# A change to a kernel

A Trainium2 kernel in raw Bass. Each change is traced through the code before it is run; then its result is given, and at the end why.

## The inputs

From the reference program:

~~~python
D_MODEL = 1024
BATCH = 1
SEQ = 256
DEPTH = 2
DEC_BATCH = 8
DEC_SEQ = 4
PAST_LEN = 256
PAGE_SIZE = 128
HEAD_DIM = 64
H_A = 8
H_B = 8
KV_B = 2
G_B = H_B // KV_B
H_IDX = 8
D_IDX = 64
MOBA_BLOCK = 256
MOBA_TOPK = 3
DSA_TOPK = 256
NUM_BUCKETS = 32
MAX_DISTANCE = 128
D_CONV = D_MODEL
CONV_W = 3
N_GROUPS = 4
EXPERTS_PER_GROUP = 8
N_EXPERTS = N_GROUPS * EXPERTS_PER_GROUP
EXPERT_TOPK = 2
D_EXPERT = D_MODEL // 2
EXPERT_ROWS = 128
MOBA_Q_CHUNK = 32
DSA_Q_CHUNK = 128
LN_EPS = 1e-5
N_ATTN_LAYERS = (DEPTH + 1) // 2
N_CONV_LAYERS = DEPTH // 2
ATTN_COLS = (H_A * HEAD_DIM, H_A * HEAD_DIM, H_A * HEAD_DIM,
             H_B * HEAD_DIM, KV_B * HEAD_DIM, KV_B * HEAD_DIM,
             H_IDX * D_IDX, D_IDX, H_IDX)
ATTN_SPLITS = tuple(int(s) for s in np.cumsum(ATTN_COLS)[:-1])
ATTN_IN = sum(ATTN_COLS)
ATTN_OUT = (H_A + H_B) * HEAD_DIM
kernel_name = 'hybrid_moba_dsa_shortconv_hmoe_step'
F32 = jnp.float32
~~~

The reference program's inputs, by name, type and shape:

~~~text
x_prompt: float32 [1, 256, 1024]
x_sample: float32 [8, 4, 1024]
cache_k_a: float32 [1, 20, 128, 8, 64]
cache_v_a: float32 [1, 20, 128, 8, 64]
cache_k_b: float32 [1, 20, 128, 2, 64]
cache_v_b: float32 [1, 20, 128, 2, 64]
cache_k_idx: float32 [1, 20, 128, 64]
state_conv: float32 [1, 8, 2, 1024]
page_table: int32 [8, 2]
rel_bias: float32 [32, 16]
w_attn_in: float32 [1, 1024, 2888]
w_attn_out: float32 [1, 1024, 1024]
w_conv_in: float32 [1, 1024, 3072]
conv_w: float32 [1, 3, 1024]
w_conv_out: float32 [1, 1024, 1024]
w_router_group: float32 [2, 1024, 4]
b_router_group: float32 [2, 4]
w_router_expert: float32 [2, 1024, 32]
b_router_expert: float32 [2, 32]
w_exp_gate: float32 [2, 32, 1024, 512]
w_exp_up: float32 [2, 32, 1024, 512]
w_exp_down: float32 [2, 32, 512, 1024]
ln_g: float32 [2, 2, 1024]
ln_b: float32 [2, 2, 1024]
~~~

## The kernel

This version passes the check below. Parts that the changes do not touch are left out, as marked.

~~~python
import math
from contextlib import ExitStack
import numpy as np
import concourse.bass as bass
from concourse import mybir
F32 = mybir.dt.float32
I32 = mybir.dt.int32
U32 = mybir.dt.uint32
ALU = mybir.AluOpType
ACT = mybir.ActivationFunctionType
AX = mybir.AxisListType
D = 1024
DC = D // 128
SEQ = 256
DEC_B, DEC_T = 8, 4
# ... lines 16 to 21 stand in the diff
PAST, PAGE = 256, 128
N_PAGES = PAST // PAGE
NK_S = PAST + DEC_T
HD, HA, HB, KVB, HI = 64, 8, 8, 2, 8
# ... lines 26 to 33 left out
NEG, TAKEN = -1e30, -3e38
ATTN_IN = 2888
NE, NG, EPG, FE = 32, 4, 8, 512
FC = FE // 128
CAP = 64
PASSES = -(-NTOK // CAP)
SLOTS = PASSES * NE * CAP
# ... lines 41 to 82 left out
def build(nc, t, stage=99):
    with ExitStack() as ctx:
        build_in(nc, t, ctx, stage)
def build_in(nc, t, ctx, stage):
    def sem(name):
        return ctx.enter_context(nc.semaphore(name))
    TOTAL = 53200
    mem = ctx.enter_context(nc.sbuf_tensor("mem", [128, TOTAL], F32))
    def region(lo, hi):
        at = [lo]
        def take(*dims):
# ... lines 94 to 96 left out
            assert at[0] <= hi, (lo, hi, at[0])
# ... lines 98 to 100 left out
                a = a.rearrange("p (" + " ".join(names) + ") -> p " + " ".join(names), **sizes)
            return a
# ... lines 103 to 109 stand in the diff
    XT = common(DC, NTOK)
    LNP = common(2, D)
    WR = common(DEPTH, DC, NG + NE)
    RBI = common(DEPTH, NG + NE)
    SLOTI, SLOTM, TOKI, IDXI, IDXC, FLAG = common(6), common(6), common(3), common(NE // 2), common(4), common(2)
# ... lines 115 to 122 stand in the diff
    WG = [s[:, 0:4096].rearrange("p (c f) -> p c f", c=DC) for s in slots]
    WU = [s[:, 4096:8192].rearrange("p (c f) -> p c f", c=DC) for s in slots]
    WD = [s[:, 8192:12288].rearrange("p (c n) -> p c n", c=FC) for s in slots]
    slot0 = region(S0, S0 + SLOT)
    WOUT, V, KTOK = slot0(DC, D), slot0(3, 648), slot0(3, 704)
# ... lines 128 to 130 left out
    QKVT, BM = att_rest(19, NTOK), att_rest(17, 256)
    PB, COMB = att_rest(5, 256), att_rest(4, 256)
    YT = XT
# ... lines 134 to 146 left out
    MX, SUM, RIN = work(32), work(32), work(32)
# ... lines 148 to 154 left out
    YG = region(WORK, S0)(4, D)
    WC = [slots[2 * (k // 3)][:, 4096 * (k % 3):4096 * (k % 3 + 1)].rearrange("p (c n) -> p c n", c=DC) for k in range(6)]
    WCO = region(S0 + SLOT, TOTAL)(DC, D)
    ULT = region(S0 + SLOT + 8192, TOTAL)(D)
    cv = region(WORK, S0)
    ZT, UB, HSB, CB = cv(DC, NTOK), cv(2, SEQ + 2 + DEC_B * 6), cv(2, NTOK), cv(2, NTOK)
    behind_yg = region(WORK + 4 * D, S0)
    SCW, SCT, UL = behind_yg(D), behind_yg(DC, 19), behind_yg(DC, 18)
    bank = [ctx.enter_context(nc.psum_tensor(f"bank{i}", [128, 512], F32)) for i in range(8)]
    table_d = nc.dram_tensor("bias_table", [128, 17, TABLE_W], F32).ap()
    xrows_d = [nc.dram_tensor(f"x_rows{i}", [NTOK, D], F32).ap() for i in range(DEPTH)]
# ... lines 166 to 168 left out
    ld_const, ld_x, ld_small, ld_rb, ld_ln, ld_pt, ld_wout = (sem("ld_" + n) for n in ("const", "x", "small", "rb", "ln", "pt", "wout"))
    ld_win = [sem(f"ld_win{k}") for k in range(3)]
    st_rows, st_out, st_tab, ld_bias, ld_state = (sem(n) for n in ("st_rows", "st_out", "st_tab", "ld_bias", "ld_state"))
    act_own, dve_own, pool_own = sem("act_own"), sem("dve_own"), sem("pool_own")
    rb_zero, rb_set, tab_psum, tab_sb = (sem(n) for n in ("rb_zero", "rb_set", "tab_psum", "tab_sb"))
    xT_psum, xT_evac, proj_psum, proj_evac = (sem(n) for n in ("xT_psum", "xT_evac", "proj_psum", "proj_evac"))
# ... lines 175 to 185 left out
    op_psum, op_added, ln_stat, ln_rstd, ln_done = (sem(n) for n in ("op_psum", "op_added", "ln_stat", "ln_rstd", "ln_done"))
    ro_psum, ro_top, ro_exp, ro_hot, ro_rank, ro_slot = (sem("ro_" + n) for n in ("psum", "top", "exp", "hot", "rank", "slot"))
    st_x, zero_set, st_zero, scattered, ld_tok, tok_f, tok_T, tok_idx = (
        sem(n) for n in ("st_x", "zero_set", "st_zero", "scattered", "ld_tok", "tok_f", "tok_T", "tok_idx"))
# ... lines 190 to 196 left out
    ygath = [sem(f"ygath{k}") for k in range(4)]
    y_used, pe_passed, pool_passed = sem("y_used"), sem("pe_passed"), sem("pool_passed")
    ld_wc = [sem(f"ld_wc{k}") for k in range(2)]
    cv_in_T, cv_in, cv_psum, cv_h, cv_u, cv_z, cv_lT, cv_lsb = (
# ... lines 201 to 204 left out
        def link(ins):
            n[0] += 1
            ins.then_inc(own, 1)
            eng.wait_ge(own, n[0])
        return link
    def wait(eng, s, value):
        if isinstance(value, int) and value <= 0:
            return
        eng.wait_ge(s, value)
# ... lines 214 to 219 left out
        before = sum(1 for e in range(layer * NE) if slot_of(0, e) == slot_of(layer, u))
# ... lines 221 to 224 left out
        before = layer * sum(1 for q in range(NE // 2) if q % 3 == v % 3)
        return 16 * (before + i + 1)
    def ygath_count(layer, j):
        return 16 * (layer * (2 if j % 4 < 2 else 1) + j // 4 + 1)
    AHEAD, NP, NSB = 3, 5, 4
    S_BANKS = (0, 1, 6, 7)
    tiled = "(t p) n -> p t n"
# ... lines 232 to 235 left out
    def _(sp):
# ... lines 237 to 241 left out
        for k, (lo, n) in enumerate(W_BLOCKS):
# ... lines 243 to 268 left out
        for caches, buf, ld in ((k_caches, KRAW, ld_k), (v_caches, VRAW, ld_v)):
# ... lines 270 to 283 left out
        def load_expert(layer, i, u, free=None):
            e, k = number(i, u), slot_of(layer, u)
            if free is not None:
                wait(sp, gu_psum, free)
            sp.dma_start(WG[k], t["w_exp_gate"][layer, e].rearrange("(p c) f -> p c f", c=DC)).then_inc(ld_wg[k], 16)
            sp.dma_start(WU[k], t["w_exp_up"][layer, e].rearrange("(p c) f -> p c f", c=DC)).then_inc(ld_wu[k], 16)
            if free is not None:
                wait(sp, dn_psum, free)
            sp.dma_start(WD[k], t["w_exp_down"][layer, e].rearrange("(c p) n -> p c n", p=128)).then_inc(ld_wd[k], 16)
# ... lines 293 to 301 stand in the diff
            with sp.Fori(1, NE // 6) as i:
                for u in range(6):
# ... lines 304 to 329 left out
        def load_conv(half):
            for part in range(3):
                lo = part * D + half * 512
# ... lines 333 to 339 left out
        sp.wait_ge(ln_done, 6)
        load_ln(2)
        sp.dma_start(WCO, t["w_conv_out"][0].rearrange("(c p) n -> p c n", p=128)).then_inc(ld_wout, 16)
# ... lines 343 to 346 left out
        sp.wait_ge(cv_lsb, 1)
        sp.dma_start(t["new_conv_prompt"].rearrange("l b t d -> (l b t) d"), ULT[0:2, :]).then_inc(st_out, 16)
        sp.dma_start(t["new_conv_sample"].rearrange("l b t d -> (l b t) d"), ULT[2:18, :]).then_inc(st_out, 16)
# ... lines 350 to 359 stand in the diff
        nc.gpsimd.memset(ZERO.bitcast(I32), NTOK).then_inc(zero_set, 1)
        nc.gpsimd.memset(NEGH, -0.5).then_inc(zero_set, 1)
        pool.wait_ge(zero_set, 2)
        for layer in range(DEPTH):
            pool.dma_start(slot_tok_d[layer].rearrange("(p n) o -> p (n o)", p=128), ZERO.bitcast(I32)).then_inc(st_zero, 16)
        pool.wait_ge(proj_evac, len(PROJ))
        for u in range(2 * HB):
# ... lines 367 to 371 left out
            wait(pool, att_scored, 2 * HA + u - 3)
            nc.gpsimd.tensor_tensor(COMB[:, u % 4, 0:n], BM[:, h, 256 - n:256] if qt == 0 else BM[:, h, 0:n],
                                    SELM[:, qt, 0:n], ALU.add).then_inc(comb_ready, 1)
        for b in range(DEC_B):
            lo = SEQ + DEC_T * b
            wait(pool, smp_S, b - 1)
            nc.gpsimd.tensor_copy(KTB[b % 2][:, 0:4, PAST:NK_S], QKVT[:, KA:KA + 4, lo:lo + DEC_T])
            nc.gpsimd.tensor_copy(KTB[b % 2][:, 4, PAST:NK_S], QKVT[:, KB, lo:lo + DEC_T])
# ... lines 380 to 393 stand in the diff
                pool.wait_ge(zero_set, 3)
            for i, (_, n) in enumerate(TILES):
                for k in range(2):
                    pool.indirect_dma_start(
                        out=slot_tok_d[layer], out_offset=bass.IndirectOffsetOnAxis(ap=SLOTI[0:n, 2 * i + k:2 * i + k + 1].bitcast(I32), axis=0),
                        in_=TOKI[0:n, i:i + 1].bitcast(I32), in_offset=None).then_inc(scattered, 16)
            pool.wait_ge(scattered, 96 * (layer + 1))
# ... lines 401 to 407 stand in the diff
                wait(pool, xg_T, base // 2 + q - 2)
                nc.gpsimd.tensor_copy(IDXC[0:2 * CAP, v:v + 1].bitcast(I32), IDXI[0:2 * CAP, bass.ds(q, 1)].bitcast(I32)).then_inc(idx_cur, 1)
                pool.wait_ge(idx_cur, base // 2 + q + 1)
                pool.sem_inc(pool_passed, 1)
                pool.indirect_dma_start(
                    out=XG[0:2 * CAP, v, :], out_offset=None, in_=xrows_d[layer],
                    in_offset=bass.IndirectOffsetOnAxis(ap=IDXC[0:2 * CAP, v:v + 1].bitcast(I32), axis=0),
                    bounds_check=NTOK - 1, oob_is_err=False).then_inc(gath[v], 16)
# ... lines 416 to 424 left out
            with pool.If(full > 0):
                with pool.Fori(1, PASSES) as r:
                    with pool.Fori(0, NE) as e:
                        n = (r - 1) * NE + e
                        pool.wait_ge(s["T"], n)
                        pool.dma_start(IDXC[0:CAP, 0:1].bitcast(I32), slot_tok_d[layer][bass.ds((r * NE + e) * CAP, CAP)]).then_inc(s["tok"], 16)
                        pool.wait_ge(s["tok"], 16 * (n + 1))
                        pool.sem_inc(pool_passed, 1)
                        pool.indirect_dma_start(
                            out=XG[0:CAP, 0, :], out_offset=None, in_=xrows_d[layer],
                            in_offset=bass.IndirectOffsetOnAxis(ap=IDXC[0:CAP, 0:1].bitcast(I32), axis=0),
                            bounds_check=NTOK - 1, oob_is_err=False).then_inc(s["gath"], 16)
                pool.wait_ge(s["st"], 16 * n_more)
            with pool.Else():
                pool.nop()
# ... lines 440 to 459 stand in the diff
        if stage < 6:
            return
        experts(0)
        if stage < 8:
            return
        rstd(2)
        experts(1)
    @block.scalar
    def _(act):
        link = linker(act, act_own)
        def copy(out, in_):
            return nc.scalar.copy(out, in_)
# ... lines 472 to 476 left out
        for i in range(DEPTH):
            act.dma_start(WR[:, i, :, 0:NG], t["w_router_group"][i].rearrange("(c p) n -> p c n", p=128)).then_inc(ld_small, 16)
            act.dma_start(WR[:, i, :, NG:NG + NE], t["w_router_expert"][i].rearrange("(c p) n -> p c n", p=128)).then_inc(ld_small, 16)
            act.dma_start(RBI[:, i, 0:NG], t["b_router_group"][i].partition_broadcast(128)).then_inc(ld_small, 16)
            act.dma_start(RBI[:, i, NG:NG + NE], t["b_router_expert"][i].partition_broadcast(128)).then_inc(ld_small, 16)
        def load_biases():
            act.wait_ge(st_tab, 16)
            def skew(offset, dims):
                return bass.AP(tensor=table_d.tensor, offset=offset, ap=dims)
            pitch = 17 * TABLE_W
            act.dma_start(BM, skew(DIST0 - 128, [[pitch - 1, 128], [TABLE_W, 17], [1, 256]])).then_inc(ld_bias, 16)
            for q in range(4):
                for g in range(2):
# ... lines 490 to 499 stand in the diff
        act.dma_start(table_d.rearrange("p h n -> h p n"), TAB[0:17, :].unsqueeze(1).to_broadcast([17, 128, TABLE_W])).then_inc(st_tab, 16)
        evac_xT(0)
        for g, (_, _, n, chunk, tile, col) in enumerate(PROJ):
# ... lines 503 to 506 left out
            if chunk is None:
                rows = TILES[tile][1]
                copy(V[0:rows, tile, col:col + n], src[0:rows, 0:n]).then_inc(proj_evac, 1)
# ... lines 510 to 523 left out
        def exps(u):
            n = 128 * (u % 2 + 1)
            act.wait_ge(att_scored, u + 1)
            nc.scalar.activation(PB[:, u % NP, 0:n], PB[:, u % NP, 0:n], ACT.Exp, bias=MX[:, u:u + 1], scale=-1.0,
                                 accum_out=SUM[:, u:u + 1]).then_inc(att_exp, 1)
# ... lines 529 to 557 left out
        for j in range(4):
            act.wait_ge(smp_scored, j + 1)
            nc.scalar.activation(PS4[:, j, :], PS4[:, j, :], ACT.Exp, bias=SMX[:, j:j + 1],
                                 accum_out=SSUM[:, j:j + 1]).then_inc(smp_exp, 1)
        for j in range(4):
            act.wait_ge(smp_T, j + 1)
            copy(PT[:, j, :, :], bank[j % 4][:, 0:384].rearrange("p (a b) -> p a b", b=128)).then_inc(smp_Tevac, 1)
        act.wait_ge(smp_yT, 1)
        copy(YT[:, :, SEQ:NTOK], bank[0][:, 0:DC * NS].rearrange("p (c n) -> p c n", c=DC)).then_inc(smp_y, 1)
        if stage < 6:
# ... lines 568 to 580 stand in the diff
            def gathered(i, v):
                Q = base // 2 + 3 * i + v
                act.wait_ge(xg_T, Q + 1)
                wait(act, gu_psum, 2 * Q - 4)
                for half in range(2):
                    last = copy(XGT[v][:, 4 * half:4 * half + 4, :],
# ... lines 587 to 617 left out
            with act.If(full > 0):
                with act.Fori(1, PASSES) as r:
                    with act.Fori(0, NE) as e:
                        n = (r - 1) * NE + e
                        act.wait_ge(s["T"], n + 1)
                        copy(XGT[0][:, :, 0:CAP], bank[0][:, 0:DC * CAP].rearrange("p (c n) -> p c n", c=DC)).then_inc(s["Tevac"], 1)
# ... lines 624 to 627 left out
                        copy(YO[0:2 * CAP, 0, :], bank[6][0:2 * CAP, :]).then_inc(s["y"], 1)
                        act.wait_ge(s["y"], n + 1)
                        store(n * CAP, ymore_d[layer], YO[0:2 * CAP, 0, :], s["st"])
# ... lines 631 to 637 stand in the diff
        act.dma_start(SCW[0:16, :], t["state_conv"].rearrange("l b w d -> (l b w) d")).then_inc(ld_state, 16)
        act.dma_start(SCW[16:19, :], t["conv_w"][0]).then_inc(ld_state, 16)
        evac_xT(2)
        act.wait_ge(cv_in_T, 1)
        copy(SCT, bank[6][:, 0:DC * 19].rearrange("p (c n) -> p c n", c=DC)).then_inc(cv_in, 1)
        for j in range(DC):
            k = j % 2
            act.wait_ge(cv_psum, 3 * j + 1)
            wait(act, cv_u, j - 1)
            copy(HSB[:, k, :], bank[3 * k][:, 0:NTOK]).then_inc(cv_h, 1)
# ... lines 648 to 654 stand in the diff
        link = linker(dve, dve_own)
        V_ = nc.vector
        V_.memset(RB[0:33, :], 0.0).then_inc(rb_set, 1)
        dve.wait_ge(rb_set, 1)
        V_.memset(RB[32:33, :], NEG).then_inc(rb_zero, 1)
        for g in range(6):
# ... lines 661 to 663 left out
            lo, cols = (0, 512) if part == 0 else (512, 192)
            V_.tensor_copy(KTOK[0:n, i, lo:lo + cols], bank[g % 4][0:n, 0:cols]).then_inc(ktok_evac, 1)
# ... lines 666 to 686 left out
        def score(u):
# ... lines 688 to 691 left out
            if h < HA:
                bias = BM[:, h, 128:256] if qt == 0 else BM[:, h, :]
            else:
                dve.wait_ge(comb_ready, u - 2 * HA + 1)
                bias = COMB[:, u % 4, 0:n]
# ... lines 697 to 745 left out
        for j in range(4):
# ... lines 747 to 750 left out
            V_.tensor_tensor(PN[:, j, :].rearrange("p (b q) -> p b q", b=DEC_B),
                             PS4[:, j, PAST:NK_S].unsqueeze(1).to_broadcast([128, DEC_B, DEC_T]),
                             NEW[:, 32 * g:32 * g + 32].rearrange("p (b q) -> p b q", b=DEC_B), ALU.mult).then_inc(smp_p, 1)
        mask = HM.unsqueeze(2).to_broadcast([128, 8, HD])
        for g in range(2):
            dve.wait_ge(smp_O, g + 1)
            V_.tensor_tensor(OM[:, 0, g, :].rearrange("p (h d) -> p h d", h=HA),
                             bank[4 + g][:, :].rearrange("p (h d) -> p h d", h=HA), mask, ALU.mult)
            for kv in range(KVB):
                heads = slice(HB // KVB * kv, HB // KVB * (kv + 1))
                last = V_.tensor_tensor(OM[:, 1, g, :].rearrange("p (h d) -> p h d", h=HB)[:, heads, :],
                                        bank[6 + g][:, HD * kv:HD * kv + HD].unsqueeze(1).to_broadcast([128, HB // KVB, HD]),
                                        mask[:, heads, :], ALU.mult)
# ... lines 764 to 839 stand in the diff
            V_.tensor_copy(IDXI[0:2 * CAP, :].bitcast(I32), bank[6][0:2 * CAP, 0:NE // 2]).then_inc(tok_idx, 1)
        def experts(layer):
            base = NE * layer
            def hidden(i, u):
# ... lines 844 to 846 left out
                V_.tensor_tensor(h, h, bank[2 + k][CAP:2 * CAP, :], ALU.mult).then_inc(h_done, 1)
                dve.wait_ge(ht_T, E + 1)
                wait(dve, dn_psum, E - 1)
# ... lines 850 to 859 left out
            with dve.If(full > 0):
                with dve.Fori(1, PASSES) as r:
                    with dve.Fori(0, NE) as e:
                        n = (r - 1) * NE + e
                        dve.wait_ge(s["silu"], n + 1)
                        V_.tensor_tensor(HID[CAP:2 * CAP, 0, :], HID[CAP:2 * CAP, 0, :], bank[2][CAP:2 * CAP, :], ALU.mult).then_inc(s["h"], 1)
                        dve.wait_ge(s["hT"], n + 1)
                        V_.tensor_copy(HT[:, 0, :, :], bank[4][:, 0:FC * CAP].rearrange("p (f n) -> p f n", f=FC)).then_inc(s["hTe"], 1)
# ... lines 868 to 885 stand in the diff
        experts(0)
        if stage < 8:
# ... lines 888 to 890 left out
        dve.wait_ge(cv_in, 1)
        for j in range(DC):
# ... lines 893 to 900 left out
            V_.tensor_tensor(us[:, :, 2:6], HSB[:, k, SEQ:NTOK].rearrange("p (b q) -> p b q", b=DEC_B),
                             gate_c[:, SEQ:NTOK].rearrange("p (b q) -> p b q", b=DEC_B), ALU.mult).then_inc(cv_u, 1)
            dve.wait_ge(cv_u, j + 1)
            w = [SCT[:, j, 16 + i:17 + i] for i in range(3)]
            V_.tensor_copy(UL[:, j, 0:2], up[:, SEQ:SEQ + 2])
            V_.tensor_copy(UL[:, j, 2:18].rearrange("p (b w) -> p b w", b=DEC_B), us[:, :, 4:6])
            link(V_.tensor_scalar(cp, up[:, 0:SEQ], w[0], None, ALU.mult))
            link(V_.tensor_scalar(cs, us[:, :, 0:4], w[0], None, ALU.mult))
            for i in (1, 2):
# ... lines 910 to 916 stand in the diff
    def _(pe):
        mm = nc.tensor.matmul
        def tr(out, in_, n):
            return nc.tensor.transpose(out, in_, ID[0:n, 0:n] if n is not None else ID[CAP:2 * CAP, CAP:2 * CAP])
# ... lines 921 to 935 stand in the diff
                pe.wait_ge(ld_win[load % 3], 16 * (load // 3 + 1))
            wait(pe, proj_evac, g - 3)
            w = WIN[load % 3][:, :, lo:lo + n]
            out = bank[4 + g % 4]
            for c in range(DC):
                if chunk is None:
                    tok, rows = TILES[tile]
# ... lines 943 to 983 left out
        def values(u):
# ... lines 985 to 988 left out
            col = 64 * h if h < HA else 512 + 64 * ((h - HA) // (HB // KVB))
# ... lines 990 to 1009 left out
        for b in range(DEC_B):
# ... lines 1011 to 1027 left out
            rows = slice(32 * (b % 4), 32 * (b % 4) + 32)
# ... lines 1029 to 1047 left out
        for g in range(2):
            pe.wait_ge(ld_v[g], 16 * 4 * 4)
            for mixer, (lo, n) in enumerate(((0, 512), (512, 128))):
                for kt in range(3):
                    for r in range(4):
                        b, rows = 4 * g + r, slice(32 * r, 32 * r + 32)
# ... lines 1054 to 1058 left out
        for c in range(DC):
            for g in range(2):
                last = mm(bank[0][:, NS * c:NS * c + NS], OM[:, c // 4, g, 128 * (c % 4):128 * (c % 4) + 128],
                          PAT[:, 32 * g:32 * g + 32], start=g == 0, stop=g == 1)
# ... lines 1063 to 1100 stand in the diff
        def experts(layer):
            base = NE * layer
# ... lines 1103 to 1179 left out
                pe.wait_ge(s["st"], 16 * n_more)
            with pe.Else():
# ... lines 1182 to 1201 stand in the diff
                pe.wait_ge(ld_wc[half], 48)
            wait(pe, cv_z, j - 1)
            for part in range(3):
                w = WC[3 * half + part]
# ... lines 1206 to 1210 left out
        pe.wait_ge(cv_in, 1)
        for c in range(DC):
# ... lines 1213 to 1220 stand in the diff
        "w_router_expert", "b_router_expert", "w_exp_gate", "w_exp_up", "w_exp_down", "ln_g", "ln_b"]
_OUTS = [("y_prompt", (1, SEQ, D)), ("y_sample", (DEC_B, DEC_T, D)),
         ("new_k_a_prompt", (1, 1, SEQ, HA, HD)), ("new_v_a_prompt", (1, 1, SEQ, HA, HD)),
         ("new_k_b_prompt", (1, 1, SEQ, KVB, HD)), ("new_v_b_prompt", (1, 1, SEQ, KVB, HD)),
         ("new_k_idx_prompt", (1, 1, SEQ, HD)), ("new_conv_prompt", (1, 1, 2, D)),
# ... lines 1226 to 1243 left out
~~~

## The check

Each version is built for the chip and then run in the instruction-level simulator with its race detector on. The run must end, and the outputs must be finite and agree with the reference within bounds. A version can fail by a data race, a semaphore race, a deadlock, NaN or inf, wrong values, a read of memory that it has not written, or a refusal by the build. The simulator fills memory that was never written with NaN and refuses most reads of bytes that still belong to an earlier tile.

## Change 1, to the kernel above

~~~diff
--- before.py
+++ after.py
@@ -16,6 +16,7 @@
 NS = DEC_B * DEC_T
 NTOK = SEQ + NS
 TILES = [(0, 128), (128, 128), (256, NS)]
+STEPS = (2, 0, 1)
 DEPTH = 2
 ALPHA = (2 * DEPTH) ** 0.25
 EPS = 1e-5
@@ -103,7 +104,7 @@
         return take
     SLOT = 3 * DC * FE
     S0 = TOTAL - 3 * SLOT
-    WORK = 9350
+    WORK = 9390
     common = region(0, WORK)
     CST = common(C_STAY)
     X = common(3, D)
@@ -115,8 +116,9 @@
     ZERO = common(SLOTS // 128)
     NEGH, L8, GT, GATE, EF, RK, QQ, SLOTF = common(1), common(8), common(6), common(6), common(6), common(6), common(6), common(6)
     TOP8, GIX, EIX, GSUM, RR, DEN = common(8), common(8), common(8), common(3), common(3), common(3)
-    HOT, HOTK, LG, PEN, RANKT, TKI, TKF = common(3, NE), common(6, NE), common(NG + NE), common(NG), common(NE), common(2 * CAP), common(2 * CAP)
+    HOT, HOTK, LG, PEN, RANKT, TKI, TKF = common(3, NE), common(6, NE), common(NG + NE), common(NG), common(2, NE), common(2 * CAP), common(2 * CAP)
     STATS, MV, VE, RSTD = common(12), common(3, 2), common(3), common(3)
+    XT_BANKS, LG_BANKS, RK_BANKS = (5, 6), (4, 0, 2), (7, 1, 3)
     ID, TRI, ONE = CST[:, C_ID:C_ID + 128], CST[:, C_TRI:C_TRI + 128], CST[:, C_ONE:C_ONE + 128]
     IOTA = CST[:, C_IOTA:C_IOTA + NE]
     slots = [mem[:, S0 + k * SLOT:S0 + (k + 1) * SLOT] for k in range(3)]
@@ -293,9 +295,10 @@
         def experts(layer):
             base = NE * layer
             load_expert(layer, 0, 2)
-            sp.wait_ge(ln_done, 6 * layer + 3)
-            sp.dma_start(xrows_d[layer][0:SEQ].rearrange(tiled, p=128), X[:, 0:2, :]).then_inc(st_x, 16)
-            sp.dma_start(xrows_d[layer][SEQ:NTOK], X[0:NS, 2, :]).then_inc(st_x, 16)
+            for j, i in enumerate(STEPS):
+                lo, n = TILES[i]
+                sp.wait_ge(ln_done, 6 * layer + j + 1)
+                sp.dma_start(xrows_d[layer][lo:lo + n], X[0:n, i, :]).then_inc(st_x, 16)
             load_ln(2 * layer + 1)
             for u in (3, 4, 5):
                 load_expert(layer, 0, u, base + u - 2)
@@ -350,10 +353,12 @@
         sp.wait_ge(st_out, 32)
         sp.wait_ge(op_psum, 6)
         experts(1)
-        sp.wait_ge(ln_done, 12)
-        sp.dma_start(t["y_prompt"][0].rearrange("(t p) d -> p t d", p=128), X[:, 0:2, :]).then_inc(st_out, 16)
-        sp.dma_start(t["y_sample"].rearrange("b t d -> (b t) d"), X[0:NS, 2, :]).then_inc(st_out, 16)
-        sp.wait_ge(st_out, 64)
+        for j, i in enumerate(STEPS):
+            lo, n = TILES[i]
+            sp.wait_ge(ln_done, 9 + j + 1)
+            out = t["y_prompt"][0, lo:lo + n] if n == 128 else t["y_sample"].rearrange("b t d -> (b t) d")
+            sp.dma_start(out, X[0:n, i, :]).then_inc(st_out, 16)
+        sp.wait_ge(st_out, 80)
     @block.gpsimd
     def _(pool):
         link = linker(pool, pool_own)
@@ -380,14 +385,14 @@
             nc.gpsimd.tensor_copy(KTB[b % 2][0:64, 5, PAST:NK_S], QKVT[0:64, KI, lo:lo + DEC_T]).then_inc(k_new, 1)
         if stage < 5:
             return
-        def rstd(k, tiles=range(3)):
-            for i in tiles:
+        def rstd(k):
+            for j, i in enumerate(STEPS):
                 n = TILES[i][1]
-                pool.wait_ge(ln_stat, 3 * k + i + 1)
+                pool.wait_ge(ln_stat, 3 * k + j + 1)
                 nc.gpsimd.tensor_tensor(RSTD[0:n, i:i + 1], VE[0:n, i:i + 1], NEGH[0:n], ALU.pow).then_inc(ln_rstd, 1)
         def experts(layer):
             base = NE * layer
-            pool.wait_ge(ro_slot, 2 * layer + 2)
+            pool.wait_ge(ro_slot, 2 * layer + 1)
             pool.wait_ge(st_zero, 16 * DEPTH)
             if layer == 0:
                 nc.gpsimd.iota(TOKI.bitcast(I32), pattern=[[128, 3]], base=0, channel_multiplier=1).then_inc(zero_set, 1)
@@ -401,7 +406,7 @@
             pool.dma_start(TKI[0:NE // 2, :].bitcast(I32), slot_tok_d[layer][0:NE * CAP].rearrange("(e j) o -> e (j o)", e=NE // 2)).then_inc(ld_tok, 16)
             nc.gpsimd.memset(XG, 0.0).then_inc(xg_zero, 1)
             pool.wait_ge(tok_idx, layer + 1)
-            pool.wait_ge(st_x, 32 * (layer + 1))
+            pool.wait_ge(st_x, 48 * (layer + 1))
             pool.wait_ge(xg_zero, layer + 1)
             def gather(i, v):
                 q = 3 * i + v
@@ -440,20 +445,21 @@
             for k in range(2):
                 pool.wait_ge(st_y[k], 16 * (NE // 2) * (layer + 1))
             for j in range(6):
-                n = TILES[j // 2][1]
+                i = STEPS[j // 2]
+                n, col = TILES[i][1], 2 * i + j % 2
                 if j >= 4:
                     pool.wait_ge(y_used, 6 * layer + j - 3)
                 with pool.If(full > 0):
                     pool.indirect_dma_start(
                         out=YG[0:n, j % 4, :], out_offset=None, in_=ymore_d[layer],
-                        in_offset=bass.IndirectOffsetOnAxis(ap=SLOTM[0:n, j:j + 1].bitcast(I32), axis=0),
+                        in_offset=bass.IndirectOffsetOnAxis(ap=SLOTM[0:n, col:col + 1].bitcast(I32), axis=0),
                         bounds_check=SLOTS - NE * CAP - 1, oob_is_err=False).then_inc(s["more"], 16)
                     pool.wait_ge(s["more"], 16 * (j + 1))
                 with pool.Else():
                     pool.nop()
                 pool.indirect_dma_start(
                     out=YG[0:n, j % 4, :], out_offset=None, in_=yslot_d[layer],
-                    in_offset=bass.IndirectOffsetOnAxis(ap=SLOTI[0:n, j:j + 1].bitcast(I32), axis=0),
+                    in_offset=bass.IndirectOffsetOnAxis(ap=SLOTI[0:n, col:col + 1].bitcast(I32), axis=0),
                     bounds_check=NE * CAP - 1, oob_is_err=False).then_inc(ygath[j % 4], 16)
             rstd(2 * layer + 1)
         rstd(0)
@@ -490,10 +496,22 @@
                     act.dma_start(SBIAS[32 * q:32 * q + 32, g, :],
                                   skew(DIST0 - PAST + 8 * g * TABLE_W, [[TABLE_W, 8], [pitch - 1, 4], [1, NK_S]])).then_inc(ld_bias, 16)
             act.dma_start(SMASK[0:NS, :], skew(DIST0 - PAST + 16 * TABLE_W, [[4 * pitch, 8], [pitch - 1, 4], [1, NK_S]])).then_inc(ld_bias, 16)
-        def evac_xT(k):
-            for c in range(DC):
-                act.wait_ge(xT_psum, DC * k + c + 1)
-                copy(XT[:, c, :], bank[c % 4][:, 0:NTOK]).then_inc(xT_evac, 1)
+        def evac_xT(k, steps=range(3)):
+            for j in steps:
+                lo, n = TILES[STEPS[j]]
+                for half in range(2):
+                    act.wait_ge(xT_psum, 6 * k + 2 * j + half + 1)
+                    copy(XT[:, 4 * half:4 * half + 4, lo:lo + n],
+                         bank[XT_BANKS[half]][:, :].rearrange("p (c n) -> p c n", c=4)[:, :, 0:n]).then_inc(xT_evac, 1)
+        def route(layer):
+            for j, i in enumerate(STEPS):
+                evac_xT(2 * layer + 1, [j])
+                m, n = 3 * layer + j, TILES[i][1]
+                act.wait_ge(ro_top, 2 * m + 1)
+                nc.scalar.activation(L8[0:n, 0:NG], L8[0:n, 0:NG], ACT.Exp, bias=GT[0:n, 0:1],
+                                     accum_out=GSUM[0:n, i:i + 1]).then_inc(ro_exp, 1)
+                act.wait_ge(ro_top, 2 * m + 2)
+                nc.scalar.activation(RR[0:n, i:i + 1], TOP8[0:n, 1:2], ACT.Exp, bias=GT[0:n, 1:2]).then_inc(ro_exp, 1)
         act.wait_ge(tab_psum, 1)
         copy(TAB[0:17, :], bank[7][0:17, 0:TABLE_W]).then_inc(tab_sb, 1)
         act.wait_ge(tab_sb, 1)
@@ -568,13 +586,6 @@
             return
         def experts(layer):
             base = NE * layer
-            for i in range(3):
-                act.wait_ge(ro_top, 2 * (3 * layer + i) + 1)
-                nc.scalar.activation(L8[0:TILES[i][1], 0:NG], L8[0:TILES[i][1], 0:NG], ACT.Exp, bias=GT[0:TILES[i][1], 0:1],
-                                     accum_out=GSUM[0:TILES[i][1], i:i + 1]).then_inc(ro_exp, 1)
-                act.wait_ge(ro_top, 2 * (3 * layer + i) + 2)
-                nc.scalar.activation(RR[0:TILES[i][1], i:i + 1], TOP8[0:TILES[i][1], 1:2], ACT.Exp,
-                                     bias=GT[0:TILES[i][1], 1:2]).then_inc(ro_exp, 1)
             def store(row0, table, y, done):
                 return act.dma_start(table[bass.ds(row0, CAP)].rearrange("j (h n) -> h j n", h=2),
                                      y).then_inc(done, 16)
@@ -631,7 +642,7 @@
                 act.wait_ge(s["st"], 16 * n_more)
             with act.Else():
                 act.nop()
-        evac_xT(1)
+        route(0)
         experts(0)
         if stage < 8:
             return
@@ -648,7 +659,7 @@
         act.wait_ge(cv_lT, 1)
         copy(ULT[0:18, 0:512], bank[6][0:18, :])
         copy(ULT[0:18, 512:D], bank[7][0:18, :]).then_inc(cv_lsb, 1)
-        evac_xT(3)
+        route(1)
         experts(1)
     @block.vector
     def _(dve):
@@ -764,76 +775,92 @@
             last.then_inc(smp_cut, 1)
         if stage < 5:
             return
-        def norm_rows(k, i):
+        def norm_rows(k, j):
+            i = STEPS[j]
             n = TILES[i][1]
             x = X[0:n, i, :]
             V_.bn_stats(STATS[0:n, 0:6], X[0:n, i, 0:512])
             link(V_.bn_stats(STATS[0:n, 6:12], X[0:n, i, 512:D]))
             link(V_.bn_aggr(MV[0:n, i, :], STATS[0:n, :]))
             V_.tensor_scalar(VE[0:n, i:i + 1], MV[0:n, i, 1:2], EPS, None, ALU.add).then_inc(ln_stat, 1)
-            dve.wait_ge(ln_rstd, 3 * k + i + 1)
-            link(V_.tensor_scalar(x, x, MV[0:n, i, 0:1], RSTD[0:n, i:i + 1], ALU.subtract, ALU.mult))
             dve.wait_ge(ld_ln, 32 * (k + 1))
-            link(V_.tensor_tensor(x, x, LNP[0:n, 0, :], ALU.mult))
-            V_.tensor_tensor(x, x, LNP[0:n, 1, :], ALU.add).then_inc(ln_done, 1)
-        def mixed(k, first):
+            link(V_.scalar_tensor_tensor(x, x, MV[0:n, i, 0:1], LNP[0:n, 0, :], ALU.subtract, ALU.mult))
+            dve.wait_ge(ln_rstd, 3 * k + j + 1)
+            V_.scalar_tensor_tensor(x, x, RSTD[0:n, i:i + 1], LNP[0:n, 1, :], ALU.mult, ALU.add).then_inc(ln_done, 1)
+        def mixed(layer, j):
+            i = STEPS[j]
+            n = TILES[i][1]
+            dve.wait_ge(op_psum, 3 * layer + j + 1)
+            parts = ([bank[2 * i + half][:, :] for half in range(2)] if n == 128
+                     else [bank[4][NS * r:NS * r + NS, 0:D // 4] for r in range(4)])
+            for r, y in enumerate(parts):
+                w = D // len(parts)
+                x = X[0:n, i, w * r:w * r + w]
+                last = V_.scalar_tensor_tensor(x, x, ALPHA, y, ALU.mult, ALU.add)
+            link(last)
+            norm_rows(2 * layer, j)
+        def choose(layer, j):
+            i, m = STEPS[j], 3 * layer + j
+            n = TILES[i][1]
+            if j > 0:
+                dve.wait_ge(ro_exp, 2 * m)
+            dve.wait_ge(ro_psum, m + 1)
+            link(V_.tensor_tensor(LG[0:n, :], bank[LG_BANKS[j]][0:n, 0:NG + NE], RBI[0:n, layer, :], ALU.add))
+            link(V_.tensor_copy(L8[0:n, 0:NG], LG[0:n, 0:NG]))
+            link(V_.max(TOP8[0:n, :], L8[0:n, :]))
+            link(V_.max_index(GIX[0:n, :].bitcast(U32), TOP8[0:n, :], L8[0:n, :]))
+            V_.tensor_scalar(GT[0:n, 0:1], TOP8[0:n, 0:1], -1.0, None, ALU.mult).then_inc(ro_top, 1)
+            link(V_.tensor_copy(GT[0:n, 2:3], GIX[0:n, 0:1].bitcast(U32)))
+            link(V_.tensor_scalar(PEN[0:n, :], IOTA[0:n, 0:NG], GT[0:n, 2:3], None, ALU.is_equal))
+            link(V_.tensor_scalar(PEN[0:n, :], PEN[0:n, :], -1.0, -NEG, ALU.add, ALU.mult))
+            le = LG[0:n, NG:NG + NE]
+            link(V_.tensor_tensor(le.rearrange("p (g e) -> p g e", g=NG), le.rearrange("p (g e) -> p g e", g=NG),
+                                  PEN[0:n, :].unsqueeze(2).to_broadcast([n, NG, EPG]), ALU.add))
+            link(V_.max(TOP8[0:n, :], le))
+            link(V_.max_index(EIX[0:n, :].bitcast(U32), TOP8[0:n, :], le))
+            V_.tensor_scalar(GT[0:n, 1:2], TOP8[0:n, 0:1], -1.0, None, ALU.mult).then_inc(ro_top, 1)
+            link(V_.tensor_copy(EF[0:n, 2 * i:2 * i + 2], EIX[0:n, 0:2].bitcast(U32)))
+            for k in range(2):
+                link(V_.tensor_scalar(HOTK[0:n, 2 * i + k, :], IOTA[0:n, :], EF[0:n, 2 * i + k:2 * i + k + 1], None, ALU.is_equal))
+            V_.tensor_tensor(HOT[0:n, i, :], HOTK[0:n, 2 * i, :], HOTK[0:n, 2 * i + 1, :], ALU.add).then_inc(ro_hot, 1)
+        def rank(layer, j):
+            i = STEPS[j]
+            n = TILES[i][1]
+            dve.wait_ge(ro_rank, 3 * layer + j + 1)
+            link(V_.tensor_tensor(RANKT[0:n], bank[RK_BANKS[j]][0:n, 0:NE].unsqueeze(1).to_broadcast([n, 2, NE]),
+                                  HOTK[0:n, 2 * i:2 * i + 2, :], ALU.mult))
+            link(V_.tensor_reduce(RK[0:n, 2 * i:2 * i + 2], RANKT[0:n], AX.X, ALU.add))
+        def route(layer):
+            for buf, value in ((L8, NEG), (RK, 0.0), (EF, 0.0), (QQ, 0.0)):
+                last = V_.memset(buf, value)
+            link(last)
+            dve.wait_ge(ld_small, 8 * 16)
+            mixed(layer, 0)
+            mixed(layer, 1)
+            choose(layer, 0)
+            choose(layer, 1)
+            rank(layer, 0)
+            mixed(layer, 2)
+            choose(layer, 2)
+            rank(layer, 1)
+            rank(layer, 2)
+            link(V_.scalar_tensor_tensor(SLOTF, EF, float(CAP), RK, ALU.mult, ALU.add))
+            for r in range(1, PASSES):
+                link(V_.scalar_tensor_tensor(QQ, RK, float(r * CAP), QQ, ALU.is_ge, ALU.add))
+            link(V_.scalar_tensor_tensor(SLOTF, QQ, float(NE * CAP - CAP), SLOTF, ALU.mult, ALU.add))
+            V_.tensor_copy(SLOTI.bitcast(I32), SLOTF).then_inc(ro_slot, 1)
+            link(V_.tensor_scalar(QQ, RK, float(CAP), -float(SLOTS + NE * CAP), ALU.is_lt, ALU.mult))
+            link(V_.tensor_scalar(QQ, QQ, -1.0, -float(NE * CAP), ALU.mult, ALU.add))
+            link(V_.tensor_tensor(SLOTF, SLOTF, QQ, ALU.add))
+            V_.tensor_copy(SLOTM.bitcast(I32), SLOTF)
+            link(V_.tensor_reduce(GT[0:1, 3:4], bank[RK_BANKS[2]][0:1, NE:2 * NE], AX.X, ALU.max))
+            link(V_.tensor_scalar(GT[0:1, 4:5], GT[0:1, 3:4], float(CAP), None, ALU.is_gt))
+            V_.tensor_copy(FLAG[0:1, layer:layer + 1].bitcast(I32), GT[0:1, 4:5]).then_inc(ro_slot, 1)
+            dve.wait_ge(ro_exp, 6 * (layer + 1))
             for i, (_, n) in enumerate(TILES):
-                dve.wait_ge(op_psum, first + i + 1)
-                parts = ([bank[2 * i + half][:, :] for half in range(2)] if n == 128
-                         else [bank[4][NS * r:NS * r + NS, 0:D // 4] for r in range(4)])
-                for r, y in enumerate(parts):
-                    w = D // len(parts)
-                    x = X[0:n, i, w * r:w * r + w]
-                    last = V_.scalar_tensor_tensor(x, x, ALPHA, y, ALU.mult, ALU.add)
-                link(last)
-                norm_rows(k, i)
-        def route(layer):
-            link(V_.memset(L8, NEG))
-            link(V_.memset(RK, 0.0))
-            link(V_.memset(EF, 0.0))
-            dve.wait_ge(ld_small, 8 * 16)
-            for i, (_, n) in enumerate(TILES):
-                m = 3 * layer + i
-                dve.wait_ge(ro_psum, m + 1)
-                link(V_.tensor_tensor(LG[0:n, :], bank[4 + i][0:n, 0:NG + NE], RBI[0:n, layer, :], ALU.add))
-                link(V_.tensor_copy(L8[0:n, 0:NG], LG[0:n, 0:NG]))
-                link(V_.max(TOP8[0:n, :], L8[0:n, :]))
-                link(V_.max_index(GIX[0:n, :].bitcast(U32), TOP8[0:n, :], L8[0:n, :]))
-                V_.tensor_scalar(GT[0:n, 0:1], TOP8[0:n, 0:1], -1.0, None, ALU.mult).then_inc(ro_top, 1)
-                link(V_.tensor_copy(GT[0:n, 2:3], GIX[0:n, 0:1].bitcast(U32)))
-                link(V_.tensor_scalar(PEN[0:n, :], IOTA[0:n, 0:NG], GT[0:n, 2:3], None, ALU.is_equal))
-                link(V_.tensor_scalar(PEN[0:n, :], PEN[0:n, :], -1.0, -NEG, ALU.add, ALU.mult))
-                le = LG[0:n, NG:NG + NE]
-                link(V_.tensor_tensor(le.rearrange("p (g e) -> p g e", g=NG), le.rearrange("p (g e) -> p g e", g=NG),
-                                      PEN[0:n, :].unsqueeze(2).to_broadcast([n, NG, EPG]), ALU.add))
-                link(V_.max(TOP8[0:n, :], le))
-                link(V_.max_index(EIX[0:n, :].bitcast(U32), TOP8[0:n, :], le))
-                V_.tensor_scalar(GT[0:n, 1:2], TOP8[0:n, 0:1], -1.0, None, ALU.mult).then_inc(ro_top, 1)
-                link(V_.tensor_copy(EF[0:n, 2 * i:2 * i + 2], EIX[0:n, 0:2].bitcast(U32)))
-                for k in range(2):
-                    link(V_.tensor_scalar(HOTK[0:n, 2 * i + k, :], IOTA[0:n, :], EF[0:n, 2 * i + k:2 * i + k + 1], None, ALU.is_equal))
-                V_.tensor_tensor(HOT[0:n, i, :], HOTK[0:n, 2 * i, :], HOTK[0:n, 2 * i + 1, :], ALU.add).then_inc(ro_hot, 1)
-                dve.wait_ge(ro_exp, 2 * m + 2)
                 link(V_.tensor_scalar(DEN[0:n, i:i + 1], RR[0:n, i:i + 1], 1.0, GSUM[0:n, i:i + 1], ALU.add, ALU.mult))
                 link(V_.reciprocal(GATE[0:n, 2 * i:2 * i + 1], DEN[0:n, i:i + 1]))
                 link(V_.tensor_tensor(GATE[0:n, 2 * i + 1:2 * i + 2], GATE[0:n, 2 * i:2 * i + 1], RR[0:n, i:i + 1], ALU.mult))
-            dve.wait_ge(ro_rank, 4 * layer + 4)
-            for i, (_, n) in enumerate(TILES):
-                for k in range(2):
-                    link(V_.tensor_tensor(RANKT[0:n, :], bank[7][0:n, 32 * i:32 * i + 32], HOTK[0:n, 2 * i + k, :], ALU.mult))
-                    link(V_.tensor_reduce(RK[0:n, 2 * i + k:2 * i + k + 1], RANKT[0:n, :], AX.X, ALU.add))
-            link(V_.scalar_tensor_tensor(SLOTF, EF, float(CAP), RK, ALU.mult, ALU.add))
-            for r in range(1, PASSES):
-                link(V_.tensor_scalar(QQ, RK, float(r * CAP), float(NE * CAP - CAP), ALU.is_ge, ALU.mult))
-                link(V_.tensor_tensor(SLOTF, SLOTF, QQ, ALU.add))
-            link(V_.tensor_copy(SLOTI.bitcast(I32), SLOTF))
-            link(V_.tensor_scalar(QQ, RK, float(CAP), -float(SLOTS + NE * CAP), ALU.is_lt, ALU.mult))
-            link(V_.tensor_scalar(QQ, QQ, -1.0, -float(NE * CAP), ALU.mult, ALU.add))
-            link(V_.tensor_tensor(SLOTF, SLOTF, QQ, ALU.add))
-            V_.tensor_copy(SLOTM.bitcast(I32), SLOTF).then_inc(ro_slot, 1)
-            link(V_.tensor_reduce(GT[0:1, 3:4], bank[7][0:1, 96:128], AX.X, ALU.max))
-            link(V_.tensor_scalar(GT[0:1, 4:5], GT[0:1, 3:4], float(CAP), None, ALU.is_gt))
-            V_.tensor_copy(FLAG[0:1, layer:layer + 1].bitcast(I32), GT[0:1, 4:5]).then_inc(ro_slot, 1)
             dve.wait_ge(ld_tok, 16 * (layer + 1))
             V_.tensor_copy(TKF[0:NE // 2, :], TKI[0:NE // 2, :].bitcast(I32)).then_inc(tok_f, 1)
             dve.wait_ge(tok_T, layer + 1)
@@ -868,18 +895,18 @@
                 dve.wait_ge(s["st"], 16 * n_more)
             with dve.Else():
                 dve.nop()
-            for i, (_, n) in enumerate(TILES):
-                x, y0, y1 = X[0:n, i, :], YG[0:n, 2 * i % 4, :], YG[0:n, 2 * i % 4 + 1, :]
-                done = 6 * layer + 2 * i
-                dve.wait_ge(ygath[2 * i % 4], ygath_count(layer, 2 * i))
+            for j, i in enumerate(STEPS):
+                n = TILES[i][1]
+                x, y0, y1 = X[0:n, i, :], YG[0:n, 2 * j % 4, :], YG[0:n, 2 * j % 4 + 1, :]
+                done = 6 * layer + 2 * j
+                dve.wait_ge(ygath[2 * j % 4], ygath_count(layer, 2 * j))
                 link(V_.tensor_scalar(y0, y0, GATE[0:n, 2 * i:2 * i + 1], None, ALU.mult))
-                dve.wait_ge(ygath[2 * i % 4 + 1], ygath_count(layer, 2 * i + 1))
+                dve.wait_ge(ygath[2 * j % 4 + 1], ygath_count(layer, 2 * j + 1))
                 V_.scalar_tensor_tensor(y1, y1, GATE[0:n, 2 * i + 1:2 * i + 2], y0, ALU.mult, ALU.add).then_inc(y_used, 1)
                 dve.wait_ge(y_used, done + 1)
                 V_.scalar_tensor_tensor(x, x, ALPHA, y1, ALU.mult, ALU.add).then_inc(y_used, 1)
                 dve.wait_ge(y_used, done + 2)
-                norm_rows(2 * layer + 1, i)
-        mixed(0, 0)
+                norm_rows(2 * layer + 1, j)
         if stage < 6:
             return
         route(0)
@@ -910,7 +937,6 @@
                 link(V_.scalar_tensor_tensor(cp, up[:, i:i + SEQ], w[i], cp, ALU.mult, ALU.add))
                 link(V_.scalar_tensor_tensor(cs, us[:, :, i:i + 4], w[i], cs, ALU.mult, ALU.add))
             V_.tensor_tensor(ZT[:, j, :], CB[:, k, :], bank[3 * k + 1][:, 0:NTOK], ALU.mult).then_inc(cv_z, 1)
-        mixed(2, 3)
         route(1)
         experts(1)
     @block.tensor
@@ -921,15 +947,19 @@
         pe.wait_ge(ld_const, 32)
         pe.wait_ge(ld_rb, 16)
         mm(bank[7][0:17, 0:TABLE_W], RB[0:33, :], OH[0:33, :], start=True, stop=True).then_inc(tab_psum, 1)
-        def transpose_x(k):
-            for c in range(DC):
-                wait(pe, xT_evac, DC * k + c - 3)
-                for lo, n in TILES:
-                    last = tr(bank[c % 4][:, lo:lo + n], X[0:n, lo // 128, 128 * c:128 * c + 128], n)
-                last.then_inc(xT_psum, 1)
+        def transpose_x(k, steps=range(3)):
+            for j in steps:
+                i = STEPS[j]
+                n = TILES[i][1]
+                for half in range(2):
+                    m = 6 * k + 2 * j + half
+                    wait(pe, xT_evac, m - 1)
+                    for c in range(4):
+                        last = tr(bank[XT_BANKS[half]][:, 128 * c:128 * c + n], X[0:n, i, 128 * (4 * half + c):128 * (4 * half + c + 1)], n)
+                    last.then_inc(xT_psum, 1)
         pe.wait_ge(ld_x, 32)
         transpose_x(0)
-        pe.wait_ge(xT_evac, DC)
+        pe.wait_ge(xT_evac, 6)
         pe.wait_ge(tab_sb, 1)
         for g, (load, lo, n, chunk, tile, _) in enumerate(PROJ):
             if g == 0 or PROJ[g - 1][0] != load:
@@ -1063,38 +1093,53 @@
         last.then_inc(smp_yT, 1)
         if stage < 5:
             return
-        def project(feat, w):
-            for i, (lo, n) in enumerate(TILES):
-                if n == NS:
-                    for c in range(DC):
-                        for r in range(4):
-                            last = mm(bank[4][NS * r:NS * r + NS, 0:D // 4], feat[:, c, lo:lo + n],
-                                      w[:, c, D // 4 * r:D // 4 * (r + 1)], start=c == 0, stop=c == DC - 1)
-                    last.then_inc(op_psum, 1)
-                    continue
-                for half in range(2):
-                    for c in range(DC):
-                        last = mm(bank[2 * i + half][0:n, :], feat[:, c, lo:lo + n], w[:, c, 512 * half:512 * half + 512],
-                                  start=c == 0, stop=c == DC - 1)
+        def project_small(feat, w):
+            lo = TILES[2][0]
+            for c in range(DC):
+                for r in range(4):
+                    last = mm(bank[4][NS * r:NS * r + NS, 0:D // 4], feat[:, c, lo:lo + NS],
+                              w[:, c, D // 4 * r:D // 4 * (r + 1)], start=c == 0, stop=c == DC - 1)
+            last.then_inc(op_psum, 1)
+        def project(i, half, feat, w):
+            lo, n = TILES[i]
+            for c in range(DC):
+                last = mm(bank[2 * i + half][0:n, :], feat[:, c, lo:lo + n], w[:, c, 512 * half:512 * half + 512],
+                          start=c == 0, stop=c == DC - 1)
+            if half == 1:
                 last.then_inc(op_psum, 1)
-        def route(layer):
-            k = 2 * layer + 1
-            pe.wait_ge(ln_done, 6 * layer + 3)
-            transpose_x(k)
-            pe.wait_ge(xT_evac, DC * (k + 1))
+        def logits(layer, j):
+            k, (lo, n) = 2 * layer + 1, TILES[STEPS[j]]
+            pe.wait_ge(ln_done, 6 * layer + j + 1)
+            transpose_x(k, [j])
+            pe.wait_ge(xT_evac, 6 * k + 2 * j + 2)
+            for c in range(DC):
+                last = mm(bank[LG_BANKS[j]][0:n, 0:NG + NE], XT[:, c, lo:lo + n], WR[:, layer, c, :], start=c == 0, stop=c == DC - 1)
+            last.then_inc(ro_psum, 1)
+        def ranks(layer, j):
+            pe.wait_ge(ro_hot, 3 * layer + j + 1)
+            out, (_, n) = bank[RK_BANKS[j]], TILES[STEPS[j]]
+            for q in range(j):
+                rows = TILES[STEPS[q]][1]
+                mm(out[0:n, 0:NE], ONE[0:rows, 0:n], HOT[0:rows, STEPS[q], :], start=q == 0, stop=False)
+            last = mm(out[0:n, 0:NE], TRI[0:n, 0:n], HOT[0:n, STEPS[j], :], start=j == 0, stop=True)
+            if j == 2:
+                for q in range(3):
+                    rows = TILES[STEPS[q]][1]
+                    last = mm(out[0:1, NE:2 * NE], ONE[0:rows, 0:1], HOT[0:rows, STEPS[q], :], start=q == 0, stop=q == 2)
+            last.then_inc(ro_rank, 1)
+        def mix_and_route(layer, feat, w):
+            project_small(feat, w)
+            project(0, 0, feat, w)
+            project(0, 1, feat, w)
             pe.wait_ge(ld_small, 8 * 16)
-            for i, (lo, n) in enumerate(TILES):
-                for c in range(DC):
-                    last = mm(bank[4 + i][0:n, 0:NG + NE], XT[:, c, lo:lo + n], WR[:, layer, c, :], start=c == 0, stop=c == DC - 1)
-                last.then_inc(ro_psum, 1)
-            for i, (_, n) in enumerate(TILES):
-                pe.wait_ge(ro_hot, 3 * layer + i + 1)
-                for j in range(i):
-                    mm(bank[7][0:n, 32 * i:32 * i + 32], ONE[:, 0:n], HOT[:, j, :], start=j == 0, stop=False)
-                mm(bank[7][0:n, 32 * i:32 * i + 32], TRI[0:n, 0:n], HOT[0:n, i, :], start=i == 0, stop=True).then_inc(ro_rank, 1)
-            for i, (_, n) in enumerate(TILES):
-                last = mm(bank[7][0:1, 96:128], ONE[0:n, 0:1], HOT[0:n, i, :], start=i == 0, stop=i == 2)
-            last.then_inc(ro_rank, 1)
+            logits(layer, 0)
+            project(1, 0, feat, w)
+            logits(layer, 1)
+            ranks(layer, 0)
+            project(1, 1, feat, w)
+            logits(layer, 2)
+            ranks(layer, 1)
+            ranks(layer, 2)
             pe.wait_ge(tok_f, layer + 1)
             tr(bank[6][0:2 * CAP, 0:NE // 2], TKF[0:NE // 2, :], NE // 2).then_inc(tok_T, 1)
             pe.wait_ge(tok_idx, layer + 1)
@@ -1182,20 +1227,18 @@
                 pe.nop()
         pe.wait_ge(smp_y, 1)
         pe.wait_ge(ld_wout, 16)
-        project(YT, WOUT)
-        if stage < 6:
-            return
-        route(0)
+        mix_and_route(0, YT, WOUT)
         experts(0)
         if stage < 8:
             return
-        pe.wait_ge(ln_done, 6)
-        transpose_x(2)
+        for j in range(3):
+            pe.wait_ge(ln_done, 3 + j + 1)
+            transpose_x(2, [j])
         pe.wait_ge(ld_state, 32)
         for c in range(DC):
             last = tr(bank[6][:, 19 * c:19 * c + 19], SCW[0:19, 128 * c:128 * c + 128], 19)
         last.then_inc(cv_in_T, 1)
-        pe.wait_ge(xT_evac, 3 * DC)
+        pe.wait_ge(xT_evac, 18)
         for j in range(DC):
             half = j // 4
             if j % 4 == 0:
@@ -1213,8 +1256,7 @@
             last = tr(bank[6 + c // 4][0:18, 128 * (c % 4):128 * (c % 4) + 128], UL[:, c, :], 128)
         last.then_inc(cv_lT, 1)
         pe.wait_ge(ld_wout, 32)
-        project(ZT, WCO)
-        route(1)
+        mix_and_route(1, ZT, WCO)
         experts(1)
 _INS = ["x_prompt", "x_sample", "cache_k_a", "cache_v_a", "cache_k_b", "cache_v_b", "cache_k_idx", "state_conv", "page_table",
         "rel_bias", "w_attn_in", "w_attn_out", "w_conv_in", "conv_w", "w_conv_out", "w_router_group", "b_router_group",
~~~

### Trace

1. Hunks in order.
- `STEPS = (2, 0, 1)`: tile order for norms and routing.
- `WORK` 9350 to 9390; `RANKT` grows by 32 words; `XT_BANKS` (5,6), `LG_BANKS` (4,0,2), `RK_BANKS` (7,1,3).
- SP: `xrows_d` and output stores per tile; `st_x` 48 per layer, `st_out` 80.
- Pool: `rstd` and gathers in STEPS order; `ro_slot` wait lowered to `2*layer+1`.
- ACT: `evac_xT` per tile half, 6 counts per k; router exps move into `route`.
- DVE: `norm_rows` fused; `mixed`, `choose`, `rank` interleaved.
- PE: `transpose_x` on banks 5/6; `mix_and_route` interleaves projection, logits, ranks.

2. Space. `common` needs 32 more words and gets 40. The regions starting at `WORK` lose 40 words. S0 = 53200 − 36864 = 16336, so WORK..S0 is 6946 words. `cv` needs 2304 + 580 + 576 + 576 = 4036. `behind_yg` needs 4096 + 1024 + 152 + 144 = 5416. Both fit. The bounds of `work` and `att_rest` are left out.

3. Does the interleave deadlock? Layer 0 by hand.
- PE: `op_psum` 1 (tile 2), 2 (tile 0); `logits(0)` waits `ln_done` 1, given by `mixed(0)` after `op_psum` 1 and Pool's `ln_rstd` 1.
- Transposes m = 6, 7 wait `xT_evac` 5, 6, already met. ACT waits `xT_psum` 7, 8, then `ro_top` 1, 2.
- DVE: `mixed(1)` needs `op_psum` 2, issued before `logits(0)`. `choose(0)` needs `ro_psum` 1.
- `logits(1)` needs `ln_done` 2 and `xT_evac` 10. ACT reaches that copy after `ro_top` 2, from `choose(0)`, which needs nothing later from PE.
- `choose(1)` needs `ro_exp` 2 and `ro_psum` 2; `rank(0)` needs `ro_rank` 1, from `ranks(0)` after `ro_hot` 1.
- `mixed(2)` needs `op_psum` 3 from `project(1,1)`; `logits(2)` then gets `ln_done` 3; `ranks(1)`, `ranks(2)` get `ro_hot` 2, 3.
- Layer 1: k = 3, m = 18..23, final wait 24; `xT_evac` 18 closes k = 2. No cycle forms.

4. PSUM banks, writer against earlier reader.
- Bank 4: projection read by `mixed(0)`, then logits written after `ln_done` 1, which follows `link(last)`. Ordered.
- Bank 0: `mixed(1)` reads banks 0, 1; `logits(1)` waits `ln_done` 2; `ranks(1)` on bank 1 comes later still.
- Banks 2, 3: `logits(2)` waits `ln_done` 3, and `ranks(2)` follows it.
- Banks 5, 6: half m waits `xT_evac` m−1, the copy of m−2 on the same bank. ACT reads 5 while PE writes 6.
- Last attention readers: `OM` reads banks 4..7 on DVE; the YT matmuls consume `OM` (their wait is left out) and lead to `smp_y`, which PE waits for.
- `tr(bank[6]..., TKF)` follows `xT_evac` 12. In layer 1, `cv_lT` writes banks 6, 7; `logits(1,0)` waits only `ln_done` 7 and `xT_evac` 17, not `cv_lsb`.

5. Follow that last point. Is the transpose into bank 6 (m = 19) ordered after `copy(ULT[0:18, 0:512], bank[6]...)`? It waits `xT_evac` ≥ 18, an ACT count issued before the ULT copies, so that wait does not cover them. Chain through DVE: `ln_done` 7 needs `ld_ln` ≥ 96, from `load_ln(2)`, issued by SP after `ln_done` 6 and before `sp.wait_ge(cv_lsb, 1)`. That does not cover them either. `op_psum` 4 needs `ld_wout` 32, the `WCO` load, also printed before the `cv_lsb` wait. In the old code the transposes used banks 0..3, and bank 6 was next written only after `pe.wait_ge(xT_evac, DC * (k + 1))`, counts ACT raised behind the ULT copies. That wait is now later than the bank 6 write. The m = 18 transposes target bank 5 and add no wait beyond `xT_evac` 17. Lines 343–346, 888–890 and 1206–1210 are left out, but they precede `cv_lT`, and an event before the ULT copy cannot order anything after it. On DVE, between `cv_z` and `mixed(1,0)` the printed waits are `ld_small`, `op_psum`, `ld_ln`, `ln_rstd`; Pool's `rstd(2)` waits only `ln_stat`. Between `cv_lT` and `mix_and_route(1, ...)` PE has only `pe.wait_ge(ld_wout, 32)`. The ACT read of `bank[6][0:18, :]` and the PE write of `bank[6][:, 128c:128c+32]` overlap in bytes and nothing orders them: a write-after-read race. Bank 7 is safe, since `ranks(1,0)` follows `xT_evac` 20.

6. The same question at k = 2. The SCW transposes write `bank[6][:, 19c:19c+19]` directly after `transpose_x(2, [2])`, whose half 1 (m = 17) filled bank 6 and raised `xT_psum` 18. ACT's `evac_xT(2)` reads bank 6 after `xT_psum` 18. PE waits only `ld_state` 32 before the SCW transposes; `pe.wait_ge(xT_evac, 18)` comes after them. `ld_state` is raised by DMAs ACT issues before `evac_xT(2)`. So PE overwrites columns 0..151 of bank 6 with no order against ACT's copy of tile 1, chunks 4..7. The Trainium skill's page "PSUM — Partial Sum Buffer" states that a TensorE write and a ScalarE read on one bank and quadrant collide. This race holds on every schedule and comes before step 5; without the detector XT chunks 4 and 5 of tile 1 would be corrupted.

7. Earlier places. At k = 0, PROJ writes `bank[4 + g % 4]` after `xT_evac` 6, ordered. `YT = XT`: the evac of tile 2 writes columns 256..287 after `project_small` completes through `ln_done` 1; tile 0 columns are written after `ln_done` 2, which follows `op_psum` 2; tile 1 after `op_psum` 3. Ordered.

8. DVE scratch. `choose(j)` rewrites `L8`, `GT`, `TOP8` after `ro_exp` ≥ 2m: ACT done. For j = 0 the earlier wait `6 * (layer + 1)` covers it. `HOT` is not linked but PE waits `ro_hot`. `SLOTF` is read by the unlinked `SLOTI` copy and rewritten two links later. `QQ` memset is covered by `link(last)`. The `SLOTM` copy precedes the second `ro_slot` increment, and Pool uses it long after `tok_idx`, raised by a later DVE instruction. `ro_slot` has one incrementer.

9. Counts and values. `st_out`: 32 + 48 = 80. `ygath_count` follows j. `scalar_tensor_tensor` in the norm gives ((x − mean)·g)·rstd + b, equal to the old form. In `ranks(2)` the second group's `start` clears bank 3's bits after the first group has stopped, leaving data intact. Whether `is_ge` is legal as first op there: the Trainium skill does not say; the old code used it in `tensor_scalar` only, leaving a small refusal risk.

10. Weighing. Layer 0 runs without deadlock. The first fault reached is step 6: SCW transposes into bank 6 unordered with ACT's evacuation of the last XT half, certain on every schedule; step 5 is a second race of the same kind. The forecast is a data race on PSUM bank 6.

Verdict before the run: it fails with a data race (chance of passing: 4 in 100).

### Result

The version failed with a data race.

~~~text
PsumBankConflict: PSUM bank conflict (core 0): Activation READ(bank6) and the earlier PE WRITE(bank6) both use PSUM bank 6, partitions 0-31, and nothing orders them: the earlier instruction is PE instruction #1807 and engine Activation is only synchronized with PE instructions through #1799.
Prior Instruction I-6145 :  PE Matmult out=[dt.float32@bank6_set+133:[[512, 128], [1, 19]]] in=[dt.float32@mem_set:[[53200, 19], [1, 19]], dt.float32@mem_set+14382:[[53200, 19], [1, 128]]] start_tensor_calc=True stop_tensor_calc=True is_transpose=True tile_size=(32, 128) tile_position=(0, 0)  update:S[cv_in_T]++1
Current Instruction I-2487 : ACT TensorCopy wait:S[xT_psum]>=18 out=[dt.float32@mem_set+4772:[[53200, 128], [288, 4], [1, 128]]] in=[dt.float32@bank6_set:[[512, 128], [1, 512]]]  update:S[xT_evac]++1
~~~

## Trying a fix

Step 6 found this: I-6145 is the seventh SCW transpose (column 133 = 19·7 makes it the eighth, c = 7), raising `cv_in_T`; I-2487 is ACT's bank 6 copy at `xT_psum` 18. The repair waits for `xT_evac` 18 first. Step 5's slip needs `cv_lsb` 1.

~~~diff
--- before.py
+++ after.py
@@ -1236,8 +1236,8 @@
             transpose_x(2, [j])
         pe.wait_ge(ld_state, 32)
+        pe.wait_ge(xT_evac, 18)
         for c in range(DC):
             last = tr(bank[6][:, 19 * c:19 * c + 19], SCW[0:19, 128 * c:128 * c + 128], 19)
         last.then_inc(cv_in_T, 1)
-        pe.wait_ge(xT_evac, 18)
         for j in range(DC):
             half = j // 4
@@ -1257,4 +1257,5 @@
         last.then_inc(cv_lT, 1)
         pe.wait_ge(ld_wout, 32)
+        pe.wait_ge(cv_lsb, 1)
         mix_and_route(1, ZT, WCO)
         experts(1)
~~~

ACT raises `xT_evac` 18 before it waits for `cv_in_T`, so the moved wait orders the SCW transposes without a cycle. `cv_lsb` needs only `cv_lT`, which PE has already raised; waiting for it orders layer 1's bank 6 transposes and bank 7 ranks after the `ULT` copies. No count or space changes. The remaining risk is a fault hidden in layer 1 or in the left-out lines, such as a flag read. Passing is likely. Chance of passing: 85 in 100.

The patched version passed the check.

The run confirms that the patched version has no race the check can see; it was not run on a chip. The patch cures the fault. The try's "seventh SCW transpose" is false: c = 7 is the eighth. The `cv_lsb` wait, not tested alone, stands earlier than needed: `project_small` and `project(0, ...)` write banks 4, 0 and 1, so their overlap with the `ULT` copies is given up.

## Why change 1 failed

The rule is in the Trainium skill, "PSUM — Partial Sum Buffer": accesses by two engines to one bank and quadrant must be ordered by a semaphore, since a collision raises an error and corrupts reads. Before the change `evac_xT` read `bank[c % 4]`, so it never met the state transposes in bank 6. A chip could be harmed (not run): a collision, or `SCW` data in XT chunks 4 and 5 of tile 1.

The trace in hindsight. Step 6 decided it: it named the pair of accesses that the run reported and the wait for `xT_evac` 18 that came too late.

Step 2 is false in "2304 + 580 + 576 + 576 = 4036": `UB` is 2 × 306 = 612, total 4068, still within 6946. Step 4's "waits only `ln_done` 7 and `xT_evac` 17" is false: `logits(1,0)` also waits for 18, before its bank 6 transposes, and for 20; step 5 used 18.

The message does not name step 5's race. The patched version closes it through the `cv_lsb` wait, but no run showed that race. The build accepted `is_ge` in `scalar_tensor_tensor`, which settles step 9's doubt about a refusal. Steps 2, 4 (the `OM` wait) and 5 rested partly on left-out lines.

To carry over. When a change moves a PSUM producer and its evacuation to other banks, list every unchanged read and write of those banks. Check that each is ordered against the moved accesses of another engine, by a wait that stands before the later access or by a chain of waits that leads to it.
